# A change to a kernel

A Trainium2 kernel in raw Bass. Each change is traced through the code before it is run; then its result is given, and at the end why.

## The inputs

From the reference program:

~~~python
D_MODEL = 1024
BATCH = 1
SEQ = 512
DEPTH = 2
DEC_BATCH = 8
DEC_SEQ = 16
PAST_LEN = 512
CHUNK = 64
WINDOW = 128
N_WIN_CHUNKS = WINDOW // CHUNK
HEAD_DIM = 64
HEADS_A = 8
KV_HEADS_A = 2
GROUP = HEADS_A // KV_HEADS_A
SWA_SCALE = HEAD_DIM ** -0.5
HEADS_B = 8
Q_LORA = 384
KV_LORA = 128
NOPE_DIM = 64
ROPE_DIM = 32
V_DIM = 64
MLA_SCALE = (NOPE_DIM + ROPE_DIM) ** -0.5
ROPE_THETA = 10000.0
Q_BLOCK = 128
IN_SPLITS = (HEADS_A * HEAD_DIM, KV_HEADS_A * HEAD_DIM, KV_HEADS_A * HEAD_DIM, Q_LORA, KV_LORA, ROPE_DIM)
IN_W = sum(IN_SPLITS)
NUM_BUCKETS = 32
MAX_DIST = 128
D_FF = 2816
CONV_W = 3
ALPHA = (2 * DEPTH) ** 0.25
BETA = (8 * DEPTH) ** -0.25
LN_EPS = 1e-5
RMS_EPS = 1e-6
kernel_name = 'hybrid_swa_mla_convglu_stream_step'
f32 = jnp.float32
_drawn_inputs = setup_inputs
def setup_inputs(seed: int = 0) -> dict:
    key = jax.random.key(seed)
    ks = iter(jax.random.split(key, 32))
    def nrm(shape, scale):
        return jax.random.normal(next(ks), shape, f32) * scale
    L = DEPTH
    return {
        'x_prompt': nrm((BATCH, SEQ, D_MODEL), 1.0),
        'x_sample': nrm((DEC_BATCH, DEC_SEQ, D_MODEL), 1.0),
        'cache_swa_k': nrm((L, DEC_BATCH, WINDOW, KV_HEADS_A, HEAD_DIM), 1.0),
        'cache_swa_v': nrm((L, DEC_BATCH, WINDOW, KV_HEADS_A, HEAD_DIM), 1.0),
        'cache_mla_ckv': nrm((L, DEC_BATCH, PAST_LEN, KV_LORA), 1.0),
        'cache_mla_krope': nrm((L, DEC_BATCH, PAST_LEN, ROPE_DIM), 1.0),
        'state_conv': nrm((L, DEC_BATCH, CONV_W - 1, D_FF), 1.0),
        'rel_bias': nrm((NUM_BUCKETS, HEADS_A), 0.5),
        'w_in': nrm((L, D_MODEL, IN_W), D_MODEL ** -0.5),
        'attn_sinks': nrm((L, HEADS_A), 1.0),
        'q_norm': 1.0 + nrm((L, Q_LORA), 0.02),
        'w_uq': nrm((L, Q_LORA, HEADS_B, NOPE_DIM + ROPE_DIM), Q_LORA ** -0.5),
        'kv_norm': 1.0 + nrm((L, KV_LORA), 0.02),
        'w_uk': nrm((L, KV_LORA, HEADS_B, NOPE_DIM), KV_LORA ** -0.5),
        'w_uv': nrm((L, KV_LORA, HEADS_B, V_DIM), KV_LORA ** -0.5),
        'w_proj_a': nrm((L, HEADS_A * HEAD_DIM, D_MODEL), (HEADS_A * HEAD_DIM) ** -0.5),
        'w_proj_b': nrm((L, HEADS_B * V_DIM, D_MODEL), (HEADS_B * V_DIM) ** -0.5),
        'w_gate': nrm((L, D_MODEL, 2 * D_MODEL), D_MODEL ** -0.5),
        'b_gate': nrm((L, 2 * D_MODEL), 0.02),
        'w_out': nrm((L, D_MODEL, D_MODEL), D_MODEL ** -0.5 * BETA),
        'ln1_g': 1.0 + nrm((L, D_MODEL), 0.02),
        'ln1_b': nrm((L, D_MODEL), 0.02),
        'w_up': nrm((L, D_MODEL, 2 * D_FF), D_MODEL ** -0.5),
        'conv_w': nrm((L, CONV_W, D_FF), CONV_W ** -0.5),
        'conv_b': nrm((L, D_FF), 0.02),
        'w_down': nrm((L, D_FF, D_MODEL), D_FF ** -0.5 * BETA),
        'ln2_g': 1.0 + nrm((L, D_MODEL), 0.02),
        'ln2_b': nrm((L, D_MODEL), 0.02),
    }
def setup_inputs(seed=0):
    import zlib
    import numpy as np
    out = dict(_drawn_inputs(seed))
    spreads = {}
    factors = {'cache_mla_ckv': 2.826,
     'cache_mla_krope': 5.388,
     'rel_bias': 3.221,
     'attn_sinks': 8.0,
     'q_norm': 8.0,
     'kv_norm': 2.977,
     'b_gate': 8.0,
     'conv_b': 8.0}
    for name, (base, spread) in spreads.items():
        noise = np.random.default_rng([zlib.crc32(name.encode()), seed]).standard_normal(out[name].shape)
        drawn = base * np.exp(spread * noise) if base else spread * noise
        out[name] = __import__('jax').numpy.asarray(drawn.astype(out[name].dtype))
    for name, factor in factors.items():
        out[name] = (out[name] * factor).astype(out[name].dtype)
    return out
~~~

## The kernel

This version passes the check below. Parts that the changes do not touch are left out, as marked.

~~~python
from contextlib import ExitStack
import numpy as np
import concourse.bass as bass
from concourse import mybir
F32 = mybir.dt.float32
F32R = mybir.dt.float32r
ALU = mybir.AluOpType
ACT = mybir.ActivationFunctionType
AX = mybir.AxisListType.X
P = 128
DEPTH, D, SEQ, NREQ, TDEC, PAST, CHUNK, WINDOW = 2, 1024, 512, 8, 16, 512, 64, 128
TS = NREQ * TDEC
T = SEQ + TS
HT = T // 2
KD = D // P
HEADS, GROUPS, HD = 8, 2, 64
GH = HEADS // GROUPS
QL, KVL, ROPE, NOPE, VD = 384, 128, 32, 64, 64
KQ = QL // P
# ... lines 20 to 28 left out
NB = SEQ // P
# ... lines 30 to 34 left out
Z_W = [2048, 2048, 1024, 2048, 2048, 2048]
UQ_W = [1536, 1536]
SLAB_W = (Z_W + UQ_W + [2048] * KD + [2048] * 4 + [2048] * 4 + [2048] * F1 + [F1 * P] * KD + [2048] * F2 + [F2 * P] * KD)
NS = len(SLAB_W)
S_UQ = len(Z_W)
S_GATE = S_UQ + len(UQ_W)
S_PROJ = S_GATE + KD
S_OUT = S_PROJ + 4
S_UP1 = S_OUT + 4
S_DN1 = S_UP1 + F1
S_UP2 = S_DN1 + KD
S_DN2 = S_UP2 + F2
assert NS == S_DN2 + KD and NS % 2 == 0
# ... lines 48 to 54 stand in the diff
J_UP1 = J_OUT + KD + 3
J_DN1 = J_UP1 + 2 * F1
J_UP2 = J_DN1 + KD
J_DN2 = J_UP2 + 2 * F2
NJ = J_DN2 + KD + 3
JC = 3
# ... lines 61 to 67 stand in the diff
         + [(J_UP2 + 2 * k, J_UP2 + 2 * k + 1) for k in range(F2)] + [(before_norm(J_DN2, k),) * 2 for k in range(KD)])
def half_slab(s, half):
    w = SLAB_W[s % NS]
    return slice(w // 2, w) if half else slice(0, w // 2)
# ... lines 72 to 74 left out
V_QN = V_G1 + 4 * KD
V_KVN = V_QN + KQ
NV = V_KVN + 1
UNITS = [("Ap", i, g) for i in range(NB) for g in range(GH // 2)] + [("As", r, 0) for r in range(NREQ)]
# ... lines 79 to 88 stand in the diff
def halves_behind(u, step):
    n = 3 * u + step
    return [] if n % 2 else [4 + n // 2]
def gate_ends(g):
    return divmod(4 * g - 6, 3)
# ... lines 94 to 96 left out
def build(nc, inp, out):
    ctx = ExitStack()
    with ctx:
        def sb(name, shape, dt=F32):
            return ctx.enter_context(nc.sbuf_tensor(name, shape, dt))
# ... lines 102 to 106 left out
        ident = sb("ident", [P, P])
# ... lines 108 to 111 left out
        uv = sb("uv", [P, HEADS * VD])
# ... lines 113 to 122 left out
        st_ri = sb("st_ri", [P, 2, GH])
        used = [0]
        def place(name, at, shape, dt=F32):
            size = int(np.prod(shape[1:]))
            used[0] = max(used[0], at + size)
            with ExitStack() as s:
                if at:
                    s.enter_context(nc.sbuf_tensor("below_" + name, [P, at], F32))
                return s.enter_context(nc.sbuf_tensor(name, shape, dt))
        y_a = place("y_a", 0, [P, GH, T])
        cq_hi = place("cq_hi", 0, [P, KQ, T], F32R)
        v_t = place("v_t", 3 * T, [P, T])
        q_a = place("q_a", 4 * T, [P, GH, T])
# ... lines 136 to 141 stand in the diff
        cq_sq = place("cq_sq", o, [P, KQ + 1, T])
        rms = place("rms", o + 4 * T, [P, 2, T])
        o += HEADS * SEQ
        qb = place("qb", o, [P, HEADS, SEQ])
# ... lines 146 to 148 left out
        vc = place("vc", o + NREQ * WINDOW, [P, NREQ, P])
        cq_lo = place("cq_lo", o, [P, KQ, T], F32R)
        ckvc_t = place("ckvc_t", o, [P, PAST])
        krc_t = place("krc_t", o + PAST, [P, PAST])
        ckvc = place("ckvc", o + 2 * PAST, [P, 2, PAST])
        o += 2 * NREQ * P
# ... lines 155 to 160 stand in the diff
        q_rs = packed[ROPE:2 * ROPE, :].rearrange("p (r h n) -> p r h n", r=NREQ, h=HEADS)
        ckv_new = packed[64:64 + TDEC, :].rearrange("p (r n) -> p r n", r=NREQ)
        o += NREQ * P
        ckv_t = place("ckv_t", o, [P, T])
        o += T
        kr_r = place("kr_r", o, [P, T])[ROPE:2 * ROPE, :]
# ... lines 167 to 169 left out
        o += HEADS * WB
        probs = place("probs", o, [P, 2, 1024])
        probs_t = place("probs_t", o + 2048, [P, 2, 1024])
        logits = place("logits", o + 4096, [P, 2, HT])
        cqz = place("cqz", o, [P, KQ, T])
        cos_t = place("cos_t", o + 3 * T, [P, T])
        sin_t = place("sin_t", o + 4 * T, [P, T])
# ... lines 177 to 185 stand in the diff
        ya_hi = place("ya_hi", 16 * T, [P, 4, T], F32R)
        ya_lo = place("ya_lo", 20 * T, [P, 4, T], F32R)
        yb_hi = place("yb_hi", 24 * T, [P, 4, T], F32R)
        yb_lo = place("yb_lo", 28 * T, [P, 4, T], F32R)
# ... lines 190 to 210 left out
        ctx.enter_context(nc.sbuf_tensor("arena", [P, used[0]], F32))
        ps = ctx.enter_context(nc.psum_tensor("ps", [P, 8, 512], F32))
        def sem(name):
            return ctx.enter_context(nc.semaphore(name))
        raw_loaded = [sem("raw_loaded0"), sem("raw_loaded1")]
        raw_free, whi_ready, wlo_ready = sem("raw_free"), sem("whi_ready"), sem("wlo_ready")
        job_done, job_taken = sem("job_done"), sem("job_taken")
        table_loaded, consts_loaded = sem("table_loaded"), sem("consts_loaded")
        x_loaded = [sem("x_loaded%d" % k) for k in range(4)]
        table_done, table_stored, bias_loaded = sem("table_done"), sem("table_stored"), sem("bias_loaded")
        bias_tab, bias_masked = sem("bias_tab"), sem("bias_masked")
        par_loaded = sem("par_loaded")
        sinks_ready = sem("sinks_ready")
        sq_ready, rms_std, cq_scaled, cq_hi_ready, cq_lo_ready = (
            sem("sq_ready"), sem("rms_std"), sem("cq_scaled"), sem("cq_hi_ready"), sem("cq_lo_ready"))
        ckv_ready, kr_ready, qr_ready = sem("ckv_ready"), sem("kr_ready"), sem("qr_ready")
        bs_loaded = sem("bs_loaded")
        mask_made, rows_loaded = sem("mask_made"), sem("rows_loaded")
        kn_even, kn_odd, v_b_ready = sem("kn_even"), sem("kn_odd"), sem("v_b_ready")
        scores_done, peak_ready, exp_ready, probs_ready = (
            sem("scores_done"), sem("peak_ready"), sem("exp_ready"), sem("probs_ready"))
        turned, turned_act, turned_dve, out_done, out_taken = (
            sem("turned"), sem("turned_act"), sem("turned_dve"), sem("out_done"), sem("out_taken"))
        yb_hi_ready, ya_hi_ready, ya_lo_ready = sem("yb_hi_ready"), sem("ya_hi_ready"), sem("ya_lo_ready")
        yb_lo_ready = sem("yb_lo_ready")
        gates_ready, mixed, h_hi_ready, h_lo_ready = sem("gates_ready"), sem("mixed"), sem("h_hi_ready"), sem("h_lo_ready")
        gate_done, gate_taken = sem("gate_done"), sem("gate_taken")
        gate_stored = [sem("gate_stored%d" % k) for k in range(2)]
        gate_loaded = [sem("gate_loaded%d" % k) for k in range(3)]
        res_ready, first_ready, shift_ready, shifted, sq_made = (
            sem("res_ready"), sem("first_ready"), sem("shift_ready"), sem("shifted"), sem("sq_made"))
        added_d, added_sq, first_half_done = sem("added_d"), sem("added_sq"), sem("first_half_done")
        def by_half(name):
            return [sem(name + "0"), sem(name + "1")]
# ... lines 245 to 249 left out
        ext_ready, conv_ready, gelu_ready, fh_ready, fh_hi_ready, fh_lo_ready = (
            sem("ext_ready"), sem("conv_ready"), sem("gelu_ready"), sem("fh_ready"), sem("fh_hi_ready"),
            sem("fh_lo_ready"))
        ext_clear = sem("ext_clear")
        stored, layer_done = sem("stored"), sem("layer_done")
        settled = sem("settled")
        y_ready, y_stored = sem("y_ready"), sem("y_stored")
        dve_chain = sem("dve_chain")
        N_STORE = 7
        KF = KD - 2
        N_PAR = 11
        N_ROWS = 11
        gate_dram = nc.dram_tensor("gate_logits", (2 * KD, P, T), F32).ap()
        mask_dram = nc.dram_tensor("mask_rows", (2, NB, SEQ), F32).ap()
        table_dram = nc.dram_tensor("bias_table", (P * (PITCH + 1),), F32).ap()
        def cols(a):
            return slice(a * HT, (a + 1) * HT)
        def halves(ap):
            return ap.rearrange("p (a n) -> p a n", a=2)
        def pair(n, parts=slice(0, P)):
            k = 2 * (n % 4)
            return ps[parts, k:k + 2, 0:HT]
        def one(n, a):
            return ps[:, 2 * (n % 4) + a, 0:HT]
        def flat(bank, n, parts=slice(0, P)):
            return ps[parts, bank:bank + 2, :].rearrange("p a n -> p (a n)")[:, 0:n]
        def settle(eng):
            eng.sem_inc(settled, 1)
        def turned_copy(u, half):
            kind, i, g = UNITS[u]
            b, bank = u % 2, 4 + half
            if kind == "Ap":
                nk = 1 if i == 0 else 2
                to = probs_t[:, b, :].rearrange("p (k g t q) -> p g t k q", k=2, g=GROUPS, t=2)[:, half, :, 0:nk, :]
# ... lines 284 to 287 left out
            if kind == "Bp":
                nk = i + 1
                to = probs_t[:, b, :].rearrange("p (k h q) -> p k h q", k=4, h=2)[:, 0:nk, half, :]
# ... lines 291 to 304 left out
        def _(sp):
# ... lines 306 to 314 left out
            for layer in range(DEPTH):
# ... lines 316 to 390 left out
                sp.dma_start(qb[NOPE + ROPE:KB, :, :], mask_dram[0].unsqueeze(1).broadcast_to([NB, HEADS, SEQ])
                             ).then_inc(rows_loaded, 16)
                for g in range(2):
                    sp.dma_start(bias_p[:, GH * g:GH * (g + 1), :].rearrange("p (a t) n -> p a t n", a=GROUPS),
                                 bass.AP(table_dram.tensor, 2 * g * REL + P - 1,
                                         [[PITCH, P], [GH * REL, GROUPS], [REL, 2], [1, WB]])).then_inc(bias_loaded, 16)
                for s in range(5, S_GATE):
# ... lines 398 to 402 left out
                sp.wait_ge(kr_ready, layer + 1)
                settle(sp)
                sp.dma_start(kb[NOPE + ROPE:KB, :, :], mask_dram[1].unsqueeze(1).broadcast_to([NB, HEADS, SEQ])
                             ).then_inc(rows_loaded, 16)
                sp.dma_start(kb[NOPE:NOPE + ROPE, :, :], kr_r[:, 0:SEQ].unsqueeze(1).broadcast_to([ROPE, HEADS, SEQ])
                             ).then_inc(rows_loaded, 16)
                for k in range(2):
                    sp.wait_ge(qr_ready, layer * 2 + k + 1)
                    settle(sp)
# ... lines 412 to 418 stand in the diff
                sp.dma_start(out["kc_keep"][bass.ds(layer, 1)].rearrange("a p r n -> p (a r) n"),
                             at("kc_t").rearrange("a p r n -> p (a r) n")[:, :, TDEC:]).then_inc(stored, 16)
                sp.dma_start(out["vc_keep"][bass.ds(layer, 1)].rearrange("a p r n -> p (a r) n"),
                             at("vc").rearrange("a p r n -> p (a r) n")[TDEC:]).then_inc(stored, 16)
                sp.dma_start(out["k"][bass.ds(layer, 1)].rearrange("a p n -> p (a n)"), k_t[:, SEQ - WINDOW:]
                             ).then_inc(stored, 16)
                sp.dma_start(out["v"][bass.ds(layer, 1)].rearrange("a p n -> p (a n)"), v_t[:, SEQ - WINDOW:]
                             ).then_inc(stored, 16)
                sp.dma_start(out["ckv"][bass.ds(layer, 1)].rearrange("a p n -> p (a n)"), ckv_t[:]).then_inc(stored, 16)
                sp.dma_start(out["kr"][bass.ds(layer, 1)].rearrange("a p n -> p (a n)"), kr_r
                             ).then_inc(stored, 16)
                def load_cache(r):
                    sp.wait_ge(scores_done, layer * NU + (AS_LAST if r == 0 else BS_UNIT[r - 1]) + 1)
                    settle(sp)
                    if r >= 1:
                        sp.wait_ge(out_done, layer * NU + (AS_LAST if r == 1 else BS_UNIT[r - 2]) + 1)
# ... lines 435 to 438 left out
                    sp.dma_start(krc_t[ROPE:2 * ROPE, :], row("krc_t")).then_inc(bs_loaded, 16)
# ... lines 440 to 511 left out
        def _(act):
# ... lines 513 to 523 left out
            for layer in range(DEPTH):
                def high(s, i=0, per=0, jper=0, halves_=(0, 1)):
                    slab = s + i * per
                    for half in halves_:
                        act.wait_ge(raw_loaded[s % 2], layer * (NS * 8) + 8 * (slab - s % 2) + 16)
                        if S_GATE <= s - 2 < S_PROJ:
                            act.wait_ge(gate_done, layer * NG + 4 * (s - 2 - S_GATE) + 2 * half + 2)
                        else:
                            act.wait_ge(job_done, layer * NJ + (JC + USERS[s - 2][half] + 1) + i * jper)
                        c = half_slab(s, half)
                        A(w_hi[:, s % 2, c], w_raw[:, s % 2, c], ACT.Copy).then_inc(whi_ready, 1)
                def job(n):
                    act.wait_ge(job_done, layer * NJ + JC + n + 1)
                def taken(n):
                    act.wait_ge(job_taken, layer * NJ + n + 2)
                for k in range(KQ + 1):
                    taken(J_CQ + k)
                    src = cqz[:, k, :] if k < KQ else ckv_t[:]
                    A(cq_sq[:, k, :], src, ACT.Square).then_inc(sq_ready, 1)
                    if k == 1:
# ... lines 544 to 565 stand in the diff
                    act.wait_ge(peak_ready, layer * NU + u + 1)
                    if kind == "Ap":
                        n = P if i == 0 else WB
                        for t in range(GH):
# ... lines 570 to 576 left out
                    else:
                        if u >= 2:
                            act.wait_ge(turned, layer * NU + u - 1)
# ... lines 580 to 588 left out
                def turned_half(u):
                    kind, i, g = UNITS[u]
                    b = u % 2
                    act.wait_ge(turned, layer * NU + u + 1)
                    if u >= 2:
                        act.wait_ge(out_done, layer * NU + u - 1)
                    A(*turned_copy(u, 0), ACT.Copy).then_inc(turned_act, 1)
                def take_gate(g):
# ... lines 597 to 600 left out
                    A(logits[:, g % 2, :], ps[:, 7, 0:HT], ACT.Identity,
                      bias=vec[:, V_BG + m % 2 * KD + m // 2:V_BG + m % 2 * KD + m // 2 + 1]).then_inc(gate_taken, 1)
                    if g % 2 == 1:
                        high(S_GATE + 2 + m // 2, halves_=(m % 2,))
                take_gate(0)
                exps(0)
                exps(1)
# ... lines 608 to 620 stand in the diff
                    if k == 0:
                        act.wait_ge(out_taken, layer * NU + NU)
                    A(ya_hi[:, k, :], y_a[:, k, :], ACT.Copy).then_inc(ya_hi_ready, 1)
                for k in range(4):
                    act.wait_ge(job_taken, layer * NJ + J_UV + 2)
# ... lines 626 to 638 left out
                def shift(job0):
                    act.wait_ge(job_done, layer * NJ + JC + job0 + J_SHIFT + 1)
                    A(halves(mean[:]), pair(job0 + J_SHIFT), ACT.Copy, scale=-1.0 / P).then_inc(shift_ready, 1)
# ... lines 642 to 751 left out
        def _(dve):
            chained = [0]
            def link(ins):
                chained[0] += 1
                ins.then_inc(dve_chain, 1)
                dve.wait_ge(dve_chain, chained[0])
# ... lines 758 to 760 left out
            TT, TSC, STT = dve.tensor_tensor, dve.tensor_scalar, dve.scalar_tensor_tensor
# ... lines 762 to 773 left out
            for layer in range(DEPTH):
                restart()
                def job(n):
                    dve.wait_ge(job_done, layer * NJ + JC + n + 1)
                def take(n, to, src=None):
                    job(n)
                    dve.tensor_copy(to, pair(n) if src is None else src).then_inc(job_taken, 1)
# ... lines 781 to 792 left out
                def take_queries(n, to, streams):
                    job(n)
                    src = pair(n)
                    dve.tensor_copy(to[:, 0:HT], src[:, 0, :])
                    dve.tensor_copy(to[:, HT:SEQ], src[:, 1, 0:SEQ - HT])
                    src = src[:, 1, SEQ - HT:]
# ... lines 799 to 804 left out
                for k, n in enumerate((J_SCQ, J_SCKV)):
                    dve.wait_ge(rms_std, layer * 2 + k + 1)
                    link(dve.reciprocal(rms[:, k, :], rms[:, k, :]))
                    dve.sem_inc(job_taken, 1)
# ... lines 809 to 813 left out
                for k in range(KQ):
                    dve.wait_ge(cq_hi_ready, layer * KQ + k + 1)
                    TT(cq_lo[:, k, :], cqz[:, k, :], cq_hi[:, k, :].bitcast(F32), ALU.subtract).then_inc(cq_lo_ready, 1)
                dve.wait_ge(cq_lo_ready, layer * KQ + KQ)
                for t in range(2):
                    take_queries(J_QA2 + t, q_a[:, 2 + t, :], streams_a(2 + t))
                take(J_KA, halves(k_t[:]))
                take(J_VA, halves(v_t[:]))
                take(J_WUK, w_uk[:].rearrange("p a n -> p (a n)"), ps[:, 2 * (J_WUK % 4), :])
                for k in range(4):
                    job(J_KN + k)
                    dve.tensor_copy(kb[0:NOPE, 2 * k + 1, :], ps[NOPE:P, 2 * ((J_KN + k) % 4), :]).then_inc(kn_odd, 1)
# ... lines 826 to 831 stand in the diff
                    for hh in range(2):
                        hp = slice(hh * NOPE, (hh + 1) * NOPE)
                        dve.tensor_copy(qb[0:NOPE, 2 * k + hh, 0:HT], src[hp, 0, :])
# ... lines 835 to 862 stand in the diff
                    dve.wait_ge(scores_done, layer * NU + u + 1)
                    if kind[0] == "A" and u >= 2:
                        dve.wait_ge(turned, layer * NU + u - 1)
                    if kind == "Ap":
                        n = P if i == 0 else WB
                        heads = lambda x: x.rearrange("p (g t) -> p g t", g=GROUPS)[:, :, 2 * g:2 * g + 2]
                        two = lambda x: x.rearrange("p (g t) -> p g t", g=GROUPS)
                        pr = probs[:, b, :].rearrange("p (a n) -> p a n", a=GH)[:, :, 0:n]
                        sc = flat(2 * b, 1024).rearrange("p (a n) -> p a n", a=GH)[:, :, 0:n]
                        bias = bias_p[:, GH * g:GH * (g + 1), WB - n:]
                        link(STT(pr, sc, SWA_SCALE, bias, ALU.mult, ALU.add))
                        link(dve.tensor_reduce(two(st_mx[:, b, :]), pr, AX, ALU.max))
                        link(STT(two(st_nm[:, b, :]), two(st_mx[:, b, :]), -1.0, heads(nsink_p[:]), ALU.mult, ALU.min))
                        TT(two(st_d[:, b, :]), two(st_nm[:, b, :]), heads(sink_p[:]), ALU.add).then_inc(peak_ready, 1)
                    elif kind == "As":
# ... lines 878 to 881 left out
                        TT(st_d[:, b, 0:1], st_nm[:, b, 0:1], sink_s[:], ALU.add).then_inc(peak_ready, 1)
                    else:
# ... lines 884 to 889 left out
                        TSC(st_nm[:, b, 0:m], st_mx[:, b, 0:m], -MLA_SCALE, None, ALU.mult).then_inc(peak_ready, 1)
                def normalise(u):
                    kind, i, g = UNITS[u]
                    b = u % 2
                    dve.wait_ge(exp_ready, layer * NU + u + 1)
# ... lines 895 to 899 left out
                    for t in range(m):
                        pr = probs[:, b, t * (1024 // m):t * (1024 // m) + n]
                        ins = TSC(pr, pr, st_ri[:, b, t:t + 1], None, ALU.mult)
                    ins.then_inc(probs_ready, 1)
                def turned_half(u):
                    dve.wait_ge(turned, layer * NU + u + 1)
                    if u >= 2:
                        dve.wait_ge(out_done, layer * NU + u - 1)
                    dve.tensor_copy(*turned_copy(u, 1)).then_inc(turned_dve, 1)
                def take_out(u):
                    kind, i, g = UNITS[u]
                    o = ps[:, 6, :]
                    dve.wait_ge(out_done, layer * NU + u + 1)
                    if kind == "Ap":
# ... lines 914 to 920 stand in the diff
                        to, src = q_lat[:, i, :], o[:, 0:P]
                    dve.tensor_copy(to, src).then_inc(out_taken, 1)
                dve.wait_ge(bias_loaded, 16 * HEADS + (layer + 1) * 32)
                dve.memset(bias_p[0:CHUNK, :, WB - CHUNK:], NEG).then_inc(bias_masked, 1)
                dve.memset(bias_p[CHUNK:, :, 0:CHUNK], NEG).then_inc(bias_masked, 1)
                dve.wait_ge(stored, layer * (16 * N_STORE) + 16 * (N_STORE - 1))
                dve.wait_ge(sinks_ready, layer * 2 + 2)
                dve.wait_ge(bias_masked, layer * 2 + 2)
                peaks(0)
                peaks(1)
                normalise(0)
                for u in range(NU):
                    turned_half(u)
                    if u + 1 < NU:
                        normalise(u + 1)
                    if u + 2 < NU:
                        peaks(u + 2)
                    take_out(u)
                for k in range(4):
                    dve.wait_ge(ya_hi_ready, layer * 4 + k + 1)
                    TT(ya_lo[:, k, :], y_a[:, k, :], ya_hi[:, k, :].bitcast(F32), ALU.subtract).then_inc(ya_lo_ready, 1)
                take(J_UV, y_b[:, :, SEQ:], ps[:, 2 * (J_UV % 4), :].rearrange("p (k n) -> p k n", k=4))
                for k in range(4):
                    dve.wait_ge(yb_hi_ready, layer * 4 + k + 1)
                    TT(yb_lo[:, k, :], y_b[:, k, :], yb_hi[:, k, :].bitcast(F32), ALU.subtract).then_inc(yb_lo_ready, 1)
                for j in range(KD):
                    for k, to in ((0, mix_a), (1, mix_b)):
                        dve.wait_ge(gates_ready, layer * (2 * KD) + 2 * j + k + 1)
                        job(J_PROJ + 2 * j + k)
                        TT(halves(to[:]), pair(J_PROJ + 2 * j + k), halves(gates[:, j % 3, k, :]), ALU.mult
                           ).then_inc(job_taken, 1)
                    dve.wait_ge(job_taken, layer * NJ + J_PROJ + 2 * j + 3)
                    TT(mix_a[:], mix_a[:], mix_b[:], ALU.add).then_inc(mixed, 1)
                    dve.wait_ge(h_hi_ready, layer * KD + j + 1)
                    TT(h_lo[:, j, :], mix_a[:], h_hi[:, j, :].bitcast(F32), ALU.subtract).then_inc(h_lo_ready, 1)
                    dve.wait_ge(h_lo_ready, layer * KD + j + 1)
                def residual(n, k, j, n_loop):
                    dve.wait_ge(job_done, layer * NJ + JC + n_loop + j + 1)
# ... lines 959 to 1150 left out
        def _(pe):
            MM = pe.matmul
# ... lines 1153 to 1156 left out
            for layer in range(DEPTH):
                def start_job(n, i=0, per=0):
                    if n >= 4:
                        pe.wait_ge(job_taken, layer * NJ + (n - 3 + 1) + i * per)
                    else:
                        pe.wait_ge(job_taken, layer * NJ + 1)
# ... lines 1163 to 1165 left out
                def dense(n, s, tile0, tiles, hi, lo, part=None, i=0, jper=0, sper=0, ready=None):
                    start_job(n, i, jper)
                    if part is not None:
                        weights(s, part % 2, i, sper)
                    out_ = pair(n)
                    for t in range(tiles):
                        if part == 2 and t == tiles // 2:
                            weights(s, 1, i, sper)
                        if ready is not None:
                            ready(t)
                        c = (tile0 + t) * P
                        wh, wl = w_hi[:, s % 2, c:c + P], w_lo[:, s % 2, c:c + P]
                        for x, w in ((hi, wh), (lo, wh), (hi, wl)):
                            for a in range(2):
                                ins = MM(out_[:, a, :], w, x[:, t, a * HT:(a + 1) * HT],
                                         start=t == 0 and w is wh and x is hi, stop=t == tiles - 1 and w is wl)
                    ins.then_inc(job_done, 1)
# ... lines 1183 to 1210 left out
                for n, tiles in ((J_SCQ, range(KQ)), (J_SCKV, [KQ])):
                    start_job(n)
                    pe.wait_ge(consts_loaded, 32)
                    pe.wait_ge(sq_ready, layer * (KQ + 1) + tiles[-1] + 1)
                    for k in tiles:
                        ins = full(n, ones[:], cq_sq[:, k, :], k == tiles[0], k == tiles[-1])
                    ins.then_inc(job_done, 1)
# ... lines 1218 to 1221 left out
                start_job(J_WUK)
                pe.wait_ge(par_loaded, layer * (16 * N_PAR) + 16 * (N_PAR - 2))
                for k in range(4):
                    ins = pe.transpose(ps[:, 2 * (J_WUK % 4), k * P:(k + 1) * P], ukc[:, k, :], ident[:])
                ins.then_inc(job_done, 1)
                pe.wait_ge(ckv_ready, layer + 1)
                pe.wait_ge(job_taken, layer * NJ + J_WUK + 2)
                for k in range(4):
# ... lines 1230 to 1269 stand in the diff
                        for t in range(2):
                            for gg in range(GROUPS):
                                gp = slice(gg * HD, (gg + 1) * HD)
                                ins = MM(ps[:, bank + gg, t * WB:t * WB + n], q_a[gp, 2 * g + t, i * P:(i + 1) * P],
                                         k_t[gp, k0:k0 + n], start=True, stop=True)
                    elif kind == "As":
# ... lines 1276 to 1278 left out
                        s0 = SEQ + i * TDEC
                        for gg in range(GROUPS):
                            gp = slice(gg * HD, (gg + 1) * HD)
# ... lines 1282 to 1290 left out
                    else:
                        s0 = SEQ + i * TDEC
# ... lines 1293 to 1326 left out
                def values(u):
                    kind, i, g = UNITS[u]
                    b = u % 2
                    o = ps[:, 6, :]
                    pe.wait_ge(turned_act, layer * NU + u + 1)
                    pe.wait_ge(turned_dve, layer * NU + u + 1)
                    if u >= 1:
                        pe.wait_ge(out_taken, layer * NU + u)
                    pt = probs_t[:, b, :]
                    if kind == "Ap":
                        nk = 1 if i == 0 else 2
                        for k in range(nk):
                            for gg in range(GROUPS):
                                gp = slice(gg * HD, (gg + 1) * HD)
                                c0 = k * 512 + gg * 256
# ... lines 1342 to 1352 stand in the diff
                                h, hp = 2 * g + hh, slice(hh * VD, (hh + 1) * VD)
                                c0 = k * 256 + hh * P
                                ins = MM(o[hp, 0:P], v_b[:, k, h * VD:(h + 1) * VD], pt[:, c0:c0 + P],
                                         start=k == 0, stop=k == i)
                    else:
                        for k in range(PAST // P):
                            MM(o[:, 0:P], ckvc[:, i % 2, k * P:(k + 1) * P], pt[:, k * P:(k + 1) * P],
# ... lines 1360 to 1369 stand in the diff
                    j, which = divmod(m, 2)
                    if q == 0:
                        pe.wait_ge(gate_taken, layer * NG + g + 1)
                        if a == 0:
                            weights(S_GATE + j, which)
                    for t in range(4 * q, 4 * q + 4):
                        c0 = (which * KD + t) * P
                        wh, wl = w_hi[:, j % 2, c0:c0 + P], w_lo[:, j % 2, c0:c0 + P]
                        for x, w in ((x_hi, wh), (x_lo, wh), (x_hi, wl)):
                            ins = MM(ps[:, 7, 0:HT], w, x[:, t, a * HT:(a + 1) * HT],
# ... lines 1380 to 1389 stand in the diff
                        gate_half(h)
                    if u + 2 < NU:
                        scores(u + 2)
                    for h in halves_behind(u, 1):
                        gate_half(h)
                    values(u)
                    for h in halves_behind(u, 2):
                        gate_half(h)
                pe.wait_ge(out_taken, layer * NU + NU)
                pe.wait_ge(gate_taken, layer * NG + NG + 1)
                start_job(J_UV)
                for h in range(HEADS):
                    hp = slice(h % 2 * VD, (h % 2 + 1) * VD)
                    ins = MM(ps[hp, 2 * (J_UV % 4), h // 2 * TS:(h // 2 + 1) * TS], uv[:, h * VD:(h + 1) * VD],
                             q_lat[:, :, h * TDEC:(h + 1) * TDEC], start=True, stop=True)
                ins.then_inc(job_done, 1)
# ... lines 1406 to 1592 left out
~~~

## The check

Each version is built for the chip and then run in the instruction-level simulator with its race detector on. The run must end, and the outputs must be finite and agree with the reference within bounds. A version can fail by a data race, a semaphore race, a deadlock, NaN or inf, wrong values, a read of memory that it has not written, or a refusal by the build. The simulator fills memory that was never written with NaN and refuses most reads of bytes that still belong to an earlier tile.

## Change 1, to the kernel above

~~~diff
--- before.py
+++ after.py
@@ -48,7 +48,8 @@
 H_GP = S_GATE
 NS_HOST = NS + 4
 J_CQ, J_CKV, J_KR, J_QA0, J_SCQ, J_SCKV, J_QA2, J_KA, J_VA = 0, 3, 4, 5, 7, 8, 9, 11, 12
-J_WUK, J_KN, J_NOPE, J_ROPE, J_LAT, J_V, J_TOK = 13, 14, 18, 22, 26, 27, 31
+J_WUK, J_KN, J_V, J_VN, J_CN, J_NOPE, J_LAT, J_TOK = 13, 14, 18, 22, 23, 24, 30, 31
+J_ROPE = (28, 29, 32, 33)
 J_UV = 34
 J_PROJ = J_UV + 1
 J_OUT = J_PROJ + 2 * KD
@@ -61,7 +62,7 @@
 def before_norm(job0, k):
     return job0 + k + (k >= 2)
 J_SHIFT, J_SUM, J_SQUARES = 2, KD + 1, KD + 2
-USERS = ([(0, 1), (2, 3), (4, 4), (5, 6), (9, 10), (11, 12), (J_NOPE + 3,) * 2, (J_ROPE + 3,) * 2]
+USERS = ([(0, 1), (2, 3), (4, 4), (5, 6), (9, 10), (11, 12), (J_NOPE + 3,) * 2, (J_ROPE[3],) * 2]
          + [None] * KD + [(J_PROJ + 4 * k + 1, J_PROJ + 4 * k + 3) for k in range(4)]
          + [(before_norm(J_OUT, 2 * k), before_norm(J_OUT, 2 * k + 1)) for k in range(4)]
          + [(J_UP1 + 2 * k, J_UP1 + 2 * k + 1) for k in range(F1)] + [(J_DN1 + k,) * 2 for k in range(KD)]
@@ -79,10 +80,10 @@
 for _r in range(NREQ):
     for _k in (2 * _r, 2 * _r + 1):
         UNITS.append(("Bp", _k // 4, _k % 4))
-        if _k % 2 == 0:
-            UNITS.append(("Bs", _r, 0))
+    UNITS.append(("Bs", _r, 0))
 NU = len(UNITS)
 BS_UNIT = [u for u, x in enumerate(UNITS) if x[0] == "Bs"]
+B_FIRST = min(u for u, x in enumerate(UNITS) if x[0][0] == "B")
 AS_LAST = max(u for u, x in enumerate(UNITS) if x[0] == "As")
 NG = 4 * KD
 assert 2 * NG == 4 + 3 * NU // 2
@@ -136,6 +137,8 @@
         y_b = place("y_b", 4 * T, [P, 4, T])
         o = 8 * T
         q_lat = place("q_lat", o, [P, NREQ, P])
+        w_uk = place("w_uk", o, [KVL, 4, P])
+        q_nope = place("q_nope", o + 4 * P, [P, 4, TS])
         o += NREQ * P
         KB = NOPE + ROPE + NB
         kb = place("kb", o, [P, HEADS, SEQ])
@@ -155,6 +158,7 @@
         k_t = place("k_t", o, [P, T])
         o += T
         v_tok = place("v_tok", o, [P, NB, P])
+        ukc = place("ukc", o, [P, 4, KVL])
         o += NB * P
         packed = place("packed", o, [P, NREQ * P])
         v_new = packed[0:TDEC, :].rearrange("p (r n) -> p r n", r=NREQ)
@@ -177,9 +181,6 @@
         q_r = place("q_r", o + 5 * T, [P, 2, T])
         o += 4096 + T
         v_b = place("v_b", o, [P, NB, HEADS * VD])
-        ukc = place("ukc", o, [P, 4, KVL])
-        w_uk = place("w_uk", o + 4 * KVL, [KVL, 4, P])
-        q_nope = place("q_nope", o + 8 * KVL, [P, 4, TS])
         o += NB * HEADS * VD
         h_hi = place("h_hi", 0, [P, KD, T], F32R)
         h_lo = place("h_lo", KD * T, [P, KD, T], F32R)
@@ -412,7 +413,7 @@
                     for q in range(4):
                         sp.dma_start(qb[NOPE:NOPE + ROPE, 4 * k + q, :], q_r[32 * q:32 * q + 32, k, 0:SEQ]
                                      ).then_inc(rows_loaded, 16)
-                sp.wait_ge(job_taken, layer * NJ + J_ROPE + 3 + 2)
+                sp.wait_ge(job_taken, layer * NJ + J_ROPE[3] + 2)
                 settle(sp)
                 sp.dma_start(kc_t[:], at("kc_t").rearrange("a p r n -> p (a r) n")).then_inc(par_loaded, 16)
                 sp.dma_start(vc[:], at("vc").rearrange("a p r n -> p (a r) n")).then_inc(par_loaded, 16)
@@ -544,22 +545,22 @@
                         high(2)
                 high(3)
                 high(4)
+                high(5)
                 for k, (n, width) in enumerate(((J_SCQ, QL), (J_SCKV, KVL))):
                     job(n)
                     A(halves(rms[:, k, :]), pair(n), ACT.Sqrt, bias=RMS_EPS, scale=1.0 / width).then_inc(rms_std, 1)
                 for k in range(KQ):
                     act.wait_ge(cq_scaled, layer * KQ + k + 1)
                     A(cq_hi[:, k, :], cqz[:, k, :], ACT.Copy).then_inc(cq_hi_ready, 1)
-                high(5)
                 high(6)
                 for k in range(4):
                     job(J_KN + k)
                     A(kb[0:NOPE, 2 * k, :], ps[0:NOPE, 2 * ((J_KN + k) % 4), :], ACT.Copy).then_inc(kn_even, 1)
-                for s in range(7, S_GATE + 2):
-                    high(s)
                 for k in range(NB):
                     job(J_V + k)
                     A(v_b[:, k, :], ps[:, 2 * ((J_V + k) % 4), :], ACT.Copy).then_inc(v_b_ready, 1)
+                for s in range(7, S_GATE + 2):
+                    high(s)
                 def exps(u):
                     kind, i, g = UNITS[u]
                     b = u % 2
@@ -608,13 +609,14 @@
                 take_gate(1)
                 for u in range(NU):
                     turned_half(u)
+                    soon = 2 if u + 2 < NU and UNITS[u + 2][0] == "Ap" else 1
                     for g in range(NG):
-                        if gate_ends(g) in ((u, 0), (u, 1)):
+                        if gate_ends(g)[0] == u and gate_ends(g)[1] <= soon:
                             take_gate(g)
                     if u + 2 < NU:
                         exps(u + 2)
                     for g in range(NG):
-                        if gate_ends(g) == (u, 2):
+                        if gate_ends(g)[0] == u and gate_ends(g)[1] > soon:
                             take_gate(g)
                 act.wait_ge(out_taken, layer * NU + AS_LAST + 1)
                 for k in range(4):
@@ -826,6 +828,11 @@
                     dve.wait_ge(kn_even, layer * 4 + k + 1)
                     dve.wait_ge(kn_odd, layer * 4 + k + 1)
                     dve.sem_inc(job_taken, 1)
+                for k in range(NB):
+                    dve.wait_ge(v_b_ready, layer * NB + k + 1)
+                    dve.sem_inc(job_taken, 1)
+                take(J_VN, v_new.rearrange("p a n -> p (a n)"), flat(2 * (J_VN % 4), 1024, slice(0, TDEC)))
+                take(J_CN, ckv_new.rearrange("p a n -> p (a n)"), flat(2 * (J_CN % 4), 1024, slice(0, TDEC)))
                 for k in range(4):
                     job(J_NOPE + k)
                     src = pair(J_NOPE + k)
@@ -835,28 +842,25 @@
                         dve.tensor_copy(qb[0:NOPE, 2 * k + hh, HT:SEQ], src[hp, 1, 0:SEQ - HT])
                     dve.tensor_copy(q_nope[:, k, :], src[:, 1, SEQ - HT:]).then_inc(job_taken, 1)
                 for k in range(2):
-                    job(J_ROPE + 2 * k)
-                    TT(halves(cqz[:, 0, :]), pair(J_ROPE + 2 * k), halves(cos_t[:]), ALU.mult).then_inc(job_taken, 1)
-                    job(J_ROPE + 2 * k + 1)
-                    TT(halves(cqz[:, 1, :]), pair(J_ROPE + 2 * k + 1), halves(sin_t[:]), ALU.mult).then_inc(job_taken, 1)
-                    dve.wait_ge(job_taken, layer * NJ + J_ROPE + 2 * k + 3)
+                    n0, n1 = J_ROPE[2 * k:2 * k + 2]
+                    job(n0)
+                    TT(halves(cqz[:, 0, :]), pair(n0), halves(cos_t[:]), ALU.mult).then_inc(job_taken, 1)
+                    job(n1)
+                    TT(halves(cqz[:, 1, :]), pair(n1), halves(sin_t[:]), ALU.mult).then_inc(job_taken, 1)
+                    dve.wait_ge(job_taken, layer * NJ + n1 + 2)
                     link(TT(q_r[:, k, :], cqz[:, 0, :], cqz[:, 1, :], ALU.add))
                     for q in range(4):
                         ins = dve.tensor_copy(q_rs[:, :, 4 * k + q, :],
                                               q_r[32 * q:32 * q + 32, k, SEQ:].rearrange("p (r n) -> p r n", r=NREQ))
                     ins.then_inc(qr_ready, 1)
-                job(J_LAT)
-                for hh in range(2):
-                    ins = dve.tensor_copy(q_lat[:].rearrange("p r (k two n) -> p k two r n", two=2, n=TDEC)[:, :, hh],
-                                          ps[:, 2 * (J_LAT % 4) + hh, :].rearrange("p (k r n) -> p k r n", k=4, r=NREQ))
-                ins.then_inc(job_taken, 1)
-                dve.wait_ge(job_taken, layer * NJ + J_LAT + 2)
-                for k in range(NB):
-                    dve.wait_ge(v_b_ready, layer * NB + k + 1)
-                    dve.sem_inc(job_taken, 1)
-                take(J_TOK, v_tok[:].rearrange("p a n -> p (a n)"), ps[:, 2 * (J_TOK % 4), :])
-                take(J_TOK + 1, v_new.rearrange("p a n -> p (a n)"), flat(2 * ((J_TOK + 1) % 4), 1024, slice(0, TDEC)))
-                take(J_TOK + 2, ckv_new.rearrange("p a n -> p (a n)"), flat(2 * ((J_TOK + 2) % 4), 1024, slice(0, TDEC)))
+                    if k == 0:
+                        job(J_LAT)
+                        for hh in range(2):
+                            ins = dve.tensor_copy(
+                                q_lat[:].rearrange("p r (k two n) -> p k two r n", two=2, n=TDEC)[:, :, hh],
+                                ps[:, 2 * (J_LAT % 4) + hh, :].rearrange("p (k r n) -> p k r n", k=4, r=NREQ))
+                        ins.then_inc(job_taken, 1)
+                        take(J_TOK, v_tok[:].rearrange("p a n -> p (a n)"), ps[:, 2 * (J_TOK % 4), :])
                 def peaks(u):
                     kind, i, g = UNITS[u]
                     b = u % 2
@@ -914,7 +918,8 @@
                         to, src = y_a[:, 2 * g:2 * g + 2, i * P:(i + 1) * P], o[:, 0:2 * P].rearrange("p (t q) -> p t q", t=2)
                     elif kind == "As":
                         s0 = SEQ + i * TDEC
-                        to, src = y_a[:, :, s0:s0 + TDEC], o[:, 0:GH * TDEC].rearrange("p (t q) -> p t q", t=GH)
+                        dve.tensor_copy(y_a[0:HD, :, s0:s0 + TDEC], o[0:HD, 0:HD].rearrange("p (t q) -> p t q", t=GH))
+                        to, src = y_a[HD:P, :, s0:s0 + TDEC], o[HD:P, HD:P].rearrange("p (t q) -> p t q", t=GH)
                     elif kind == "Bp":
                         to, src = y_b[:, g, i * P:(i + 1) * P], o[:, 0:P]
                     else:
@@ -1230,40 +1235,46 @@
                     start_job(J_KN + k)
                     MM(ps[:, 2 * ((J_KN + k) % 4), :], w_uk[:, k, :], ckv_t[:, 0:SEQ], start=True, stop=True
                        ).then_inc(job_done, 1)
+                for b in range(NB):
+                    start_job(J_V + b)
+                    MM(ps[:, 2 * ((J_V + b) % 4), :], ckv_t[:, b * P:(b + 1) * P], uv[:], start=True, stop=True
+                       ).then_inc(job_done, 1)
+                for n, src in ((J_VN, v_t), (J_CN, ckv_t)):
+                    start_job(n)
+                    for r in range(NREQ):
+                        c = SEQ + r * TDEC
+                        ins = pe.transpose(ps[0:TDEC, 2 * (n % 4) + r // 4, (r % 4) * P:(r % 4 + 1) * P],
+                                           src[:, c:c + TDEC], ident[:])
+                    ins.then_inc(job_done, 1)
                 pe.wait_ge(cq_lo_ready, layer * KQ + KQ)
                 for k in range(4):
                     dense(J_NOPE + k, S_UQ, KQ * k, KQ, cq_hi, cq_lo, {0: 0, 2: 1}.get(k))
                 for k in range(4):
-                    dense(J_ROPE + k, S_UQ + 1, KQ * k, KQ, cq_hi, cq_lo, {0: 0, 2: 1}.get(k))
-                start_job(J_LAT)
-                for k in range(4):
-                    for hh in range(2):
-                        hp = slice(hh * NOPE, (hh + 1) * NOPE)
-                        ins = MM(ps[:, 2 * (J_LAT % 4) + hh, k * TS:(k + 1) * TS], ukc[hp, k, :], q_nope[hp, k, :],
-                                 start=True, stop=True)
-                ins.then_inc(job_done, 1)
-                for b in range(NB):
-                    start_job(J_V + b)
-                    MM(ps[:, 2 * ((J_V + b) % 4), :], ckv_t[:, b * P:(b + 1) * P], uv[:], start=True, stop=True
-                       ).then_inc(job_done, 1)
-                start_job(J_TOK)
-                for b in range(NB):
-                    ins = pe.transpose(ps[:, 2 * (J_TOK % 4), b * P:(b + 1) * P], v_t[:, b * P:(b + 1) * P], ident[:])
-                ins.then_inc(job_done, 1)
-                for k, src in ((1, v_t), (2, ckv_t)):
-                    start_job(J_TOK + k)
-                    bank = 2 * ((J_TOK + k) % 4)
-                    for r in range(NREQ):
-                        c = SEQ + r * TDEC
-                        ins = pe.transpose(ps[0:TDEC, bank + r // 4, (r % 4) * P:(r % 4 + 1) * P],
-                                           src[:, c:c + TDEC], ident[:])
-                    ins.then_inc(job_done, 1)
+                    dense(J_ROPE[k], S_UQ + 1, KQ * k, KQ, cq_hi, cq_lo, {0: 0, 2: 1}.get(k))
+                    if k == 1:
+                        start_job(J_LAT)
+                        pe.wait_ge(job_taken, layer * NJ + J_NOPE + 3 + 2)
+                        for t in range(4):
+                            for hh in range(2):
+                                hp = slice(hh * NOPE, (hh + 1) * NOPE)
+                                ins = MM(ps[:, 2 * (J_LAT % 4) + hh, t * TS:(t + 1) * TS], ukc[hp, t, :],
+                                         q_nope[hp, t, :], start=True, stop=True)
+                        ins.then_inc(job_done, 1)
+                        start_job(J_TOK)
+                        for b in range(NB):
+                            ins = pe.transpose(ps[:, 2 * (J_TOK % 4), b * P:(b + 1) * P], v_t[:, b * P:(b + 1) * P],
+                                               ident[:])
+                        ins.then_inc(job_done, 1)
                 def scores(u):
                     kind, i, g = UNITS[u]
                     b = u % 2
                     bank = 2 * b
                     if u >= 2:
                         pe.wait_ge(probs_ready, layer * NU + u - 1)
+                    if u == B_FIRST:
+                        pe.wait_ge(kr_ready, layer + 1)
+                        pe.wait_ge(qr_ready, layer * 2 + 2)
+                        pe.wait_ge(rows_loaded, layer * (16 * N_ROWS) + 16 * N_ROWS)
                     if kind == "Ap":
                         n = P if i == 0 else WB
                         k0 = (i + 1) * P - n
@@ -1342,11 +1353,8 @@
                                 ins = MM(o[gp, 0:2 * P], v_tok[:, i + 1 - nk + k, gp], pt[:, c0:c0 + 256],
                                          start=k == 0, stop=k == nk - 1)
                     elif kind == "As":
-                        for gg in range(GROUPS):
-                            gp = slice(gg * HD, (gg + 1) * HD)
-                            MM(o[gp, 0:HD], vc[:, i, gp], pt[:, gp], start=True, stop=False)
-                            ins = MM(o[gp, 0:HD], v_new[:, i, gp], pt[0:TDEC, P + gg * HD:P + (gg + 1) * HD],
-                                     start=False, stop=True)
+                        MM(o[:, 0:P], vc[:, i, :], pt[:, 0:P], start=True, stop=False)
+                        ins = MM(o[:, 0:P], v_new[:, i, :], pt[0:TDEC, P:2 * P], start=False, stop=True)
                     elif kind == "Bp":
                         for k in range(i + 1):
                             for hh in range(2):
@@ -1360,10 +1368,6 @@
                                start=k == 0, stop=False)
                         ins = MM(o[:, 0:P], ckv_new[:, i, :], pt[64:64 + TDEC, PAST:PAST + P], start=False, stop=True)
                     ins.then_inc(out_done, 1)
-                pe.wait_ge(job_taken, layer * NJ + J_UV + 1)
-                pe.wait_ge(kr_ready, layer + 1)
-                pe.wait_ge(qr_ready, layer * 2 + 2)
-                pe.wait_ge(rows_loaded, layer * (16 * N_ROWS) + 16 * N_ROWS)
                 def gate_half(h):
                     g, q = divmod(h, 2)
                     m, a = divmod(g, 2)
@@ -1380,10 +1384,14 @@
                                      start=t == 0 and w is wh and x is x_hi, stop=t == KD - 1 and w is wl)
                     if q == 1:
                         ins.then_inc(gate_done, 1)
+                pe.wait_ge(job_taken, layer * NJ + J_TOK + 2)
+                gate_half(0)
+                pe.wait_ge(job_taken, layer * NJ + J_UV + 1)
                 scores(0)
+                gate_half(1)
                 scores(1)
-                for h in range(4):
-                    gate_half(h)
+                gate_half(2)
+                gate_half(3)
                 for u in range(NU):
                     turn(u)
                     for h in halves_behind(u, 0):
~~~

### Trace

1. Hunks in order.
- Job numbers: J_KN 14-17, J_V 18-21, J_VN 22, J_CN 23, J_NOPE 24-27, J_ROPE (28, 29, 32, 33), J_LAT 30, J_TOK 31, J_UV 34.
- `USERS`: slab 7's last user becomes `J_ROPE[3]` = 33.
- `UNITS`: each "Bs" unit follows both of its "Bp" units; `B_FIRST` is added.
- `w_uk` and `q_nope` are placed at `q_lat`'s offset; `ukc` at `v_tok`'s offset; all three leave `v_b`.
- SP: the loads of `kc_t`, `vc` wait on `job_taken` for job 33.
- ACT: `high(5)` moves up; the `v_b` copies move before `high(7..)`; the `take_gate` order depends on `soon`.
- DVE: takes reordered to match the job numbers; "As" output taken in two copies from bank 6.
- PE: jobs reordered; the waits on `kr_ready`, `qr_ready`, `rows_loaded` move into `scores(B_FIRST)`; "As" values become two 128-wide matmuls; `gate_half(0)` (bank 7) runs before `scores(0)`.

2. Job order. PE increments `job_done` as 14-17, 18-21, 22, 23, 24-27, 28, 29, 30, 31, 32, 33. DVE increments `job_taken` as KN×4, V×4, VN, CN, NOPE×4, 28, 29, 30, 31, 32, 33. The sequences agree. "Job n taken" is `job_taken >= n + 2`; `start_job(n)` waits for `n - 2`, meaning job n-4 taken, the previous user of bank pair `2 * (n % 4)`. Job 22 uses banks 4-5 and needs 20, which is job 18 taken; DVE posts it after `v_b_ready >= 1`. Job 33 (banks 2-3) needs 31, job 29 taken.

3. `high(5)` waits for `USERS[3]` = jobs 5 and 6, both before J_SCQ (7), so the Sqrt behind it is not caught in a cycle. `high(6)` needs job 4, `high(7)` jobs 11 and 12, `high(8)` job 27, `high(9)` job 33. The `v_b` copies stand before `high(8)`, so jobs 22-27 can start. Loads in lines 398-402 are left out; job 33 needs only slab 7, not a later load.

4. `q_lat` overlay at offset 8T: `w_uk` holds columns 0-511, `q_nope` 512-1023, `q_lat` all 1024. The DVE write of `q_lat` follows `job(J_LAT)`, done after the matmuls that read `q_nope`; the J_KN reads of `w_uk` precede on PE, and the Trainium skill's PSUM page states that matmuls complete in program order. Is `q_nope` written before job 30 reads it? `start_job(30)` gives only 28; the added `pe.wait_ge(job_taken, ... J_NOPE + 3 + 2)` gives 29, the increment on the k = 3 `q_nope` copy. In layer 1, `take(J_WUK, w_uk...)` comes after DVE's `take(J_UV)` of layer 0, which followed the last PE read of `q_lat`.

5. `ukc` over `v_tok`: PE reads `ukc` in jobs 13 and 30; DVE writes `v_tok` after `job(31)`, later on PE than both. The DMA that fills `ukc` is in left-out lines; layer 0's last `v_tok` read lies in the attention phase, long before. `v_b` now has no tenant during jobs 18-21.

6. `v_new` and `ckv_new` are written at jobs 22 and 23 into `packed` partitions 0-15 and 64-79; `q_rs` uses 32-63. Source `ckv_t` is covered by `pe.wait_ge(ckv_ready, layer + 1)`, `v_t` by `job_taken >= 15`. The transposes keep their shapes, [128,16] into [16,128].

7. `cqz` reuse. Trip k = 0: the add reads `cqz[:, 0:2]` and is linked before trip 1 rewrites them. The removed `dve.wait_ge(job_taken, J_LAT + 2)` stood between the increment of the `q_lat` copies and the `v_b` loop's `sem_inc`s of `job_taken`, which now run before job 30; `q_lat`'s next DVE write is `take_out` of a "Bs" unit, behind `dve.wait_ge(job_taken, n1 + 2)` = 35 on trip 1, which includes job 30's increment. `cq_lo` lies under `kc_t`/`vc`; SP waits for 35, job 33 taken, the last `cq_lo` read.

8. `gate_half(0)` early. It waits for `job_taken >= 33`: job 31, banks 6-7, taken. Jobs 32 and 33 use banks 0-3, so bank 7 is free. It needs slab 8 (`high(8)`, after job 27). `scores(0)` writes banks 0-1 after `job_taken >= 35`. `take_gate(0)` writes `logits[:, 0]` at o+4096 onward, inside `q_r` (o+3200 to o+4480).

9. The removed block's waits. `kr_ready >= layer+1`, `qr_ready >= 2` and `rows_loaded >= 176` formerly stood before every `gate_half` and `scores`. They are now at unit 16 (8 "Ap" + 8 "As"). That covers the PE reads of `kb`, `qb`, `q_rs`. What else did they cover? The SP DMAs `qb[...] <- q_r[32*q:32*q+32, k, 0:SEQ]` read `q_r`, and `rows_loaded` reports their completion.

10. Layout with T = 640, HT = 320, relative to o: `probs` 0-2047, `probs_t` 2048-4095, `logits` 4096-4735. `q_r[:, 0]` is 3200-3839, `q_r[:, 1]` is 3840-4479. The DMA for k = 1 reads 3840-4351. `logits[:, 0]` is 4096-4415. The overlap is columns 4096-4351 on all 128 partitions, q = 0..3.

11. Is the ACT write of `logits[:, 0, :]` in `take_gate(0)` ordered after that DMA read? The PE chain is `job_taken >= 33`, `gate_half(0)`, `job_taken >= 35`, `scores(0)`, `gate_half(1)` with `gate_done`. Value 35 is posted by the `TT` into `cqz[:, 1]` for job 33. After it DVE still has to run `TT(q_r[:, 1, :], ...)`, which writes 3840-4479, and the four `q_rs` copies, of which the reads at `q_r[.., 1, SEQ:]` cover 4352-4479; only then comes `qr_ready` = 2 and the SP DMA. ACT reaches `take_gate(0)` after `high(9)`, whose waits are `raw_loaded` for slab 9 and `job_done` for job 33. The SP loads up to slab 7 are printed before the `qr_ready` waits; the load of slab 9 is not printed, likely among the left-out lines 398 to 402, ahead of the `qb` DMAs, and a load issued ahead of them says nothing about their completion. Lines 597-600, `take_gate`'s waits, are left out; the diff adds no `rows_loaded` wait there. In the passing code the order came through PE: `rows_loaded`, then `gate_half`, then `gate_done`. That link is gone.

12. A second overlap: `turned_half(1)` writes `probs_t[:, 1]`, 3072-4095, over `q_r[:, 0]` and the head of `q_r[:, 1]`. Its chain passes DVE's `dve.wait_ge(stored, ... 16 * (N_STORE - 1))`; those stores are issued on SP's queue after the `qb` DMAs, and by the DMA page an earlier descriptor of one engine's queue has finished reading when a later one completes, so where they use the same engines they prove the `q_r` reads ended, and this overlap is likely ordered. The `take_gate(0)` write does not have that wait, since ACT runs it before `exps(0)` and `peak_ready`. Finding: an ACT write to bytes that a DVE write, DVE reads and DMA reads touch, with no printed wait between them.

13. "As" values: `vc[:, i, :]` [128,128] against `pt[:, 0:P]` into bank 6, then `v_new[:, i, :]` on partitions 0-15 accumulates over the same columns. Blocks `o[0:64, 0:64]` and `o[64:128, 64:128]` equal the former per-group products, and `take_out` reads exactly those; `out_taken` is on the second copy.

14. Unit order: NU = 8 + 8 + 24 = 40, and 4 + 60 = 64 = 2·NG holds. `load_cache` waits use `BS_UNIT`, which follows the new order. With `soon` = 2, a gate ending at (u, 2) needs `values(u)`, which needs `turned_half(u)`, already issued on ACT; DVE's `turned_half(u)` precedes `normalise(u+1)`. No cycle appears.

15. Weighing. Job counts, bank use and the two new overlays close. The remaining fault is the moved `rows_loaded`/`qr_ready` wait: `take_gate(0)` writes `logits` over `q_r[:, 1]` in layer 0 without order against DVE's write and the SP DMA reads. The race detector should report it before any wrong value arises. The unseen waits in `take_gate` leave a small doubt. A data race is expected.

Verdict before the run: it fails with a data race (chance of passing: 14 in 100).

### Result

The version failed with a data race.

~~~text
RaceCondition: Single-core race (core 0)
WRITE(logits) without proper synchronization with prior op READ(q_r) which is DVE instruction #90, but this WRITE is only synchronized with DVE instructions through #88.
Prior Instruction I-4134 : DVE TensorCopy wait:S[dve_chain]>=5 out=[dt.float32@packed_set+32832:[[1024, 32], [128, 8], [1, 16]]] in=[dt.float32@q_r_set+1152:[[1280, 32], [1, 128]]] 
Current Instruction I-1690 : ACT Activation wait:S[gate_done]>=1 out=[dt.float32@logits_set:[[640, 128], [1, 320]]] in=[dt.float32@ps_set+3584:[[4096, 128], [1, 320]], dt.float32@vec_set+88:[[140, 128], [1, 1]], 1, 0] func=ActivationFunctionType.Identity  update:S[gate_taken]++1
~~~

## Trying a fix

Step 11 found this fault. The current instruction is ACT's `logits[:, 0, :]` write behind `gate_done>=1`; the prior one, DVE #90, reads `q_r_set+1152`, the k = 1, q = 0 copy into `q_rs`, beyond #88. ACT needs the moved `qr_ready` and `rows_loaded` waits before `take_gate(0)`; there they also cover step 12.

~~~diff
--- before.py
+++ after.py
@@ -604,4 +604,6 @@
                     if g % 2 == 1:
                         high(S_GATE + 2 + m // 2, halves_=(m % 2,))
+                act.wait_ge(qr_ready, layer * 2 + 2)
+                act.wait_ge(rows_loaded, layer * (16 * N_ROWS) + 16 * N_ROWS)
                 take_gate(0)
                 exps(0)
~~~

Both `logits` slots and ACT's `probs_t` writes now follow the `q_r` copies and DMA reads; DVE's `turned_half(1)` follows through `exp_ready`. The eleven row DMAs need DVE work up to job 33 but nothing ACT does after this point, so no cycle should arise. The count of 176 per layer is the one PE already uses. Remaining risk lies in later phases that the first fault hid, above all the layer 1 load of `ukc` over `v_tok`. Chance of passing: 80 in 100.

The patched version passed the check.

The run bears out the pair of waits: the race is gone, no deadlock appears, and the later phases, layer 1 included, pass; the patched version was not run on a chip. The patch cures the fault but gives up overlap: no gate is taken and no `exps` starts before the row DMAs land. The `qr_ready` wait repeats order that SP already gives, and `rows_loaded` also counts three DMAs that do not read `q_r`. The message names only the DVE copy; that the DMA reads need `rows_loaded` as well follows from the printed offsets. The try's argument that no cycle arises rested partly on SP's left-out lines 398 to 402; the passing run settles it.

## Why change 1 failed

Before the change, PE's `qr_ready` and `rows_loaded` waits stood ahead of every `gate_half`, so ACT inherited them through `gate_done`. The deciding rule is the check's: a write must be synchronised with earlier reads of the same bytes.

The hazard is real on a chip: the Trainium skill's architecture overview states that engines synchronise only through semaphores, so ACT could overwrite rotated queries still to be read.

The trace in hindsight. The forecast before the first run was right. Steps 9 to 11 decided it. Step 15 stressed DVE's write and the DMA reads, while the message names the DVE copy. Step 3's "`high(6)` needs job 4" is false: `high(s)` reads `USERS[s - 2]`, and `USERS[4]` is (9, 10), so it needs jobs 9 and 10; this does not bear on the fault. Step 12's range for `turned_half(1)` is too wide: `UNITS[1]` is ("Ap", 0, 1), so `nk` is 1 and only columns 3072-3583 are written, over `q_r[:, 0]` alone; the head of `q_r[:, 1]` is first overwritten from `probs_t` by `turned_half(3)`. Steps 3, 5 and 11 rested on left-out lines; the message settles step 11's doubt about the waits in `take_gate`. The second overlap of step 12, `probs_t[:, 1]` over `q_r`, remains in the patched version, and is ordered there: ACT's write follows the new waits directly, and DVE's follows them through `exp_ready`.

To carry over. When a wait is moved later on one engine, list the bytes whose reads and writes that wait covered, with every buffer placed over them, and check the first conflicting access to each, including accesses by other engines that were ordered only through the moved wait. A job counter posted before the last reads of a buffer does not by itself free it.
